# A change to a kernel

A Trainium2 kernel in Tile. Each change is traced through the code before it is run; then its result is given, and at the end why.

## The inputs

From the reference program:

~~~python
D_MODEL = 1024
BATCH = 1
SEQ = 256
DEPTH = 1
CHUNK = 64
Q_BLOCK = 2 * CHUNK
HEAD_DIM = 64
CONV_CH = 256
CONV_W = 3
SB_HEADS = 6
FOX_HEADS = 6
SB_DIM = SB_HEADS * HEAD_DIM
FOX_DIM = FOX_HEADS * HEAD_DIM
D_MIX = CONV_CH + SB_DIM + FOX_DIM
D_IN = 3 * CONV_CH + 3 * SB_DIM + 3 * FOX_DIM + FOX_HEADS
N_MOD = 6
N_EXPERTS = 32
TOP_K = 4
D_EXPERT = D_MODEL
SWIGLU_ALPHA = 1.702
SWIGLU_LIMIT = 7.0
EPS = 1e-6
kernel_name = 'hybrid_conv_stickbreak_fox_moe_adaln'
_drawn_inputs = setup_inputs
def setup_inputs(seed: int = 0) -> dict:
    key = jax.random.key(seed)
    ks = jax.random.split(key, 24)
    nrm = jax.random.normal
    f32 = jnp.float32
    L, D, E = DEPTH, D_MODEL, N_EXPERTS
    return {
        'x': nrm(ks[0], (BATCH, SEQ, D), f32),
        'c': nrm(ks[1], (BATCH, D), f32),
        'norm1_g': 1.0 + 0.05 * nrm(ks[2], (L, D), f32),
        'w_ada': 0.5 * D ** -0.5 * nrm(ks[3], (L, D, N_MOD * D), f32),
        'b_ada': 0.02 * nrm(ks[4], (L, N_MOD * D), f32),
        'w_in': D ** -0.5 * nrm(ks[5], (L, D, D_IN), f32),
        'conv_w': CONV_W ** -0.5 * nrm(ks[6], (L, CONV_W, CONV_CH), f32),
        'sb_q_g': 1.0 + 0.05 * nrm(ks[7], (L, HEAD_DIM), f32),
        'sb_k_g': 1.0 + 0.05 * nrm(ks[8], (L, HEAD_DIM), f32),
        'fox_q_g': 1.0 + 0.05 * nrm(ks[9], (L, HEAD_DIM), f32),
        'fox_k_g': 1.0 + 0.05 * nrm(ks[10], (L, HEAD_DIM), f32),
        'fox_f_b': 2.0 + 0.5 * nrm(ks[11], (L, FOX_HEADS), f32),
        'out_norm_g': 1.0 + 0.05 * nrm(ks[12], (L, D_MIX), f32),
        'w_out': D_MIX ** -0.5 * nrm(ks[13], (L, D_MIX, D), f32),
        'norm2_g': 1.0 + 0.05 * nrm(ks[14], (L, D), f32),
        'router_w': D ** -0.5 * nrm(ks[15], (L, D, E), f32),
        'router_b': 0.01 * nrm(ks[16], (L, E), f32),
        'w_mlp1': D ** -0.5 * nrm(ks[17], (L, E, D, 2 * D_EXPERT), f32),
        'b_mlp1': 0.01 * nrm(ks[18], (L, E, 2 * D_EXPERT), f32),
        'w_mlp2': D_EXPERT ** -0.5 * nrm(ks[19], (L, E, D_EXPERT, D), f32),
        'b_mlp2': 0.01 * nrm(ks[20], (L, E, D), f32),
    }
def setup_inputs(seed=0):
    import zlib
    import numpy as np
    out = dict(_drawn_inputs(seed))
    spreads = {}
    factors = {'sb_q_g': 5.896,
     'sb_k_g': 6.644,
     'fox_q_g': 6.262,
     'fox_k_g': 5.046,
     'router_b': 3.484,
     'b_mlp1': 28.214,
     'b_mlp2': 34.867}
    for name, (base, spread) in spreads.items():
        noise = np.random.default_rng([zlib.crc32(name.encode()), seed]).standard_normal(out[name].shape)
        drawn = base * np.exp(spread * noise) if base else spread * noise
        out[name] = __import__('jax').numpy.asarray(drawn.astype(out[name].dtype))
    for name, factor in factors.items():
        out[name] = (out[name] * factor).astype(out[name].dtype)
    return out
~~~

## The kernel

This version passes the check below.

~~~python
import itertools
from contextlib import ExitStack, contextmanager, nullcontext
import concourse.bass as bass
import concourse.tile as tile
from concourse import mybir
from concourse.masks import make_identity
from concourse._compat import with_exitstack
F32 = mybir.dt.float32
F32R = mybir.dt.float32r
BF16 = mybir.dt.bfloat16
I32 = mybir.dt.int32
U32 = mybir.dt.uint32
AF = mybir.ActivationFunctionType
ALU = mybir.AluOpType
AX = mybir.AxisListType
PSUM = bass.MemoryType.PSUM
P = 128
D = 1024
KD = D // P
S = 256
NT = S // P
NE = 32
TOPK = 4
HD = 64
EPS = 1e-6
BIG = -1.0e30
CH = 2048
KINDS = {"l": 7, "h": 8, "x": 2, "c": 3}
RING = "llllccchhhhhhxhhlllx"
CAP = 64
MORE = ((64, 32), (96, 64), (160, 64), (224, 32))
C_C, C_N1, C_N2, C_ON, C_CW, C_G = 0, 8, 16, 24, 32, 38
C_FB, C_RB, C_BC = 42, 48, 80
NP1 = 128
def bcast(ap, n):
    return ap.rearrange("p (a o) -> p a o", o=1).to_broadcast([ap.shape[0], ap.shape[1], n])
@with_exitstack
def trunk(ctx: ExitStack, tc: tile.TileContext, x_d, p1_d, p2_d, be_d, ada_d, win_d, wout_d, w1_d, w2_d, out_d):
    nc = tc.nc
    const = ctx.enter_context(tc.tile_pool(name="const", bufs=1))
    ring = ctx.enter_context(tc.tile_pool(name="ring", bufs=2))
    tmp = ctx.enter_context(tc.tile_pool(name="tmp", bufs=2))
    sm = ctx.enter_context(tc.tile_pool(name="sm", bufs=2))
    psA = ctx.enter_context(tc.tile_pool(name="psA", bufs=2, space=PSUM))
    psB = ctx.enter_context(tc.tile_pool(name="psB", bufs=2, space=PSUM))
    def big(kind, name):
        return ring.tile([P, CH], F32, tag=kind, bufs=KINDS[kind], name=name)
    def t2k(name, dtype=F32):
        return tmp.tile([P, 512], dtype, tag="t2", name=name)
    def t4o(name):
        return tmp.tile([P, 1024], F32, tag="o", bufs=1, name=name)
    def t1k(name, tag="aT"):
        return sm.tile([P, 256], F32, tag=tag, name=name)
    def pa(name):
        return psA.tile([P, 2, 512], F32, tag="A", name=name)
    def pj(name):
        return psB.tile([P, 512], F32, tag="J", name=name)
    def pb(name):
        return psB.tile([P, 512], F32, tag="B", name=name)
    last = []
    def mm(out, lhsT, rhs, start, stop):
        last[:] = [nc.tensor.matmul(out, lhsT, rhs, start=start, stop=stop, skip_group_check=True).ins]
    def turn(out, in_):
        last[:] = [nc.tensor.transpose(out, in_, ident).ins]
    def queue(*stages):
        for stage in stages:
            with tc.issue_after(last[0]) if last else nullcontext():
                stage()
    def mm3(out, lhsT, rhs, start, stop):
        for i, j in ((0, 0), (0, 1), (1, 0)):
            mm(out, lhsT[i].bitcast(F32R), rhs[j].bitcast(F32R), start and i + j == 0, stop and i == 1)
    def load(src, name, p=P, kind="l"):
        t = big(kind, name)[0:p, 0:src.shape[1]]
        nc.sync.dma_start(t, src)
        return t
    def split(t, name):
        hi, lo = big("h", f"{name}h"), big("h", f"{name}l")
        for i in range(2):
            cs = slice(i * CH // 2, (i + 1) * CH // 2)
            nc.scalar.copy(hi[:, cs].bitcast(F32R), t[:, cs])
            nc.vector.tensor_tensor(lo[:, cs].bitcast(F32R), t[:, cs], hi[:, cs], op=ALU.subtract)
        return hi, lo
    def view(pair, pattern, **kw):
        return tuple(t.rearrange(pattern, **kw) for t in pair)
    nc.scalar.preload_act_table_set("natural_log_exp_and_others")
    p1 = sm.tile([P, NP1], F32, tag="ox", name="p1")
    nc.scalar.dma_start(p1, p1_d)
    xr = const.tile([P, NT, D], F32, name="xr")
    nc.sync.dma_start(xr, x_d.rearrange("(t p) d -> p t d", p=P))
    fw, rw = t1k("fw"), t1k("rw")
    ident = const.tile([P, P], F32, name="ident")
    make_identity(nc, ident)
    one = const.tile([P, 1], F32, name="one")
    nc.vector.memset(one, 1.0)
    masks = big("c", "masks").rearrange("p (n c) -> p n c", c=P)
    nones, LT, NGE, zero, BD = (masks[:, i, :] for i in range(5))
    ONGT = masks[:, 5:7, :]
    NSB = masks[:, 7:10, :]
    NFX = masks[:, 10:13, :]
    ones = ONGT[:, 0, :]
    nc.vector.memset(ones, 1.0)
    nc.vector.memset(nones, -1.0)
    nc.vector.memset(zero, 0.0)
    def keep(out, src, fill, sign, op):
        nc.gpsimd.affine_select(out=out, in_=src, compare_op=op, fill=fill, base=0,
                                pattern=[[-sign, P]], channel_multiplier=sign)
    LE = sm.tile([P, P], F32, tag="ox", name="LE")
    keep(LE, ones, 0.0, -1, ALU.is_ge)
    keep(LT, ones, 0.0, -1, ALU.is_gt)
    keep(NGE, nones, 0.0, 1, ALU.is_ge)
    keep(ONGT[:, 1, :], ones, 0.0, 1, ALU.is_gt)
    GT = ONGT[:, 1, :]
    for t, sign, op in ((NSB, -1, ALU.is_gt), (NFX, 1, ALU.is_ge)):
        nc.vector.memset(t[:, 1, :], 0.0)
        for b in (0, 2):
            keep(t[:, b, :], zero, BIG, sign, op)
    nc.vector.memset(BD, 0.0)
    nc.vector.memset(BD[0:64, 0:64], 1.0)
    nc.vector.memset(BD[64:128, 64:128], 1.0)
    SELE = const.tile([P, NE], F32, name="SELE")
    for j in range(4):
        r = slice(32 * j, 32 * j + 32)
        nc.vector.tensor_copy(SELE[r, :], ident[r, r])
    SEL6 = SELE[:, 0:6]
    slots = const.tile([P, CAP + 32], F32, name="slots")
    iote = const.tile([P, NE], F32, name="iote")
    for t, base in ((slots, 1), (iote, 0)):
        n = t.shape[1]
        ints = t2k(f"iota{base}", I32)[:, 0:n]
        nc.gpsimd.iota(ints, pattern=[[1, n]], base=base, channel_multiplier=0)
        nc.vector.tensor_copy(t, ints)
    epsc = const.tile([P, 1], F32, name="epsc")
    nc.vector.memset(epsc, EPS)
    def rsqrt_mean(out, in_, n):
        nc.scalar.activation(out, in_, AF.Ln, scale=1.0 / n, bias=epsc)
        nc.scalar.activation(out, out, AF.Exp, scale=-0.5)
    hT2 = tuple(big("c", f"hT{i}").rearrange("p (k s) -> p k s", k=KD) for i in "hl")
    xn = big("x", "xn").rearrange("p (t d) -> p t d", t=NT)
    hT = big("x", "hT").rearrange("p (k s) -> p k s", k=KD)
    qkSB = big("x", "qkSB")
    v = big("x", "v").rearrange("p (t n) -> p t n", t=NT)
    ada, win, wout = {}, {}, {}
    order = "a0 a4 w0 a1 w6 a5 a2 a6 a3 a7 p0 w1 w7 p1 w2 w3 a8 a12 w4 a9 a16 w5 a10 a13 w8 a11 a17 w9 a14 a18 w10 a20 a15 w11 a19 a21 a22 a23 o1 o2 o3"
    for name in order.split():
        kind, c = name[0], int(name[1:])
        if kind == "p":
            nc.sync.dma_start((fw, rw)[c], p2_d[c])
        else:
            tiles, src = {"a": (ada, ada_d), "w": (win, win_d), "o": (wout, wout_d)}[kind]
            tiles[c] = load(src[c], name)
    be = const.tile([P, 768], F32, name="be")
    nc.sync.dma_start(be, be_d)
    silu = const.tile([P, KD], F32, name="silu")
    nc.scalar.activation(silu, p1[:, C_C:C_C + KD], AF.Exp, scale=-1.0)
    nc.vector.tensor_scalar(silu, silu, 1.0, None, op0=ALU.add)
    nc.vector.reciprocal(silu, silu)
    nc.vector.tensor_mul(silu, silu, p1[:, C_C:C_C + KD])
    silu_row = t4o("silurow")
    ps = pa("silurow").rearrange("p b n -> p (b n)")
    for k in range(KD):
        mm(ps[:, k * P:(k + 1) * P], silu[:, k:k + 1].to_broadcast([P, P]), ident, True, True)
    nc.scalar.copy(silu_row[:, 0:512], ps[:, 0:512])
    nc.vector.tensor_copy(silu_row[:, 512:D], ps[:, 512:D])
    mods = const.tile([P, 6, KD], F32, name="mods")
    bada = p1[:, C_BC:C_BC + 48].rearrange("p (m k) -> p m k", m=6)
    def mod(m, c):
        w = ada[4 * m + c].rearrange("p (i k) -> p i k", i=2)
        for i in range(2):
            k = 2 * c + i
            nc.vector.scalar_tensor_tensor(w[:, i], w[:, i], 1.0, silu_row, op0=ALU.mult, op1=ALU.mult,
                                           accum_out=mods[:, m, k:k + 1])
    def biased(m, n, c):
        cs = slice(2 * c, 2 * c + 2)
        nc.vector.tensor_tensor(mods[:, m:m + n, cs], mods[:, m:m + n, cs], bada[:, m:m + n, cs], op=ALU.add)
    def shift_scale(m, c, gain):
        biased(m, 2, c)
        cs = slice(2 * c, 2 * c + 2)
        nc.vector.scalar_tensor_tensor(mods[:, m + 1, cs], mods[:, m + 1, cs], 1.0, p1[:, gain + 2 * c:gain + 2 * c + 2],
                                       op0=ALU.add, op1=ALU.mult)
    def on_rows(ps, m, c):
        for i in range(2):
            mm(ps[:, i * P:(i + 1) * P], mods[:, m, 2 * c + i:2 * c + i + 1].to_broadcast([P, P]), ident, True, True)
    xn2 = const.tile([P, NT, D], F32, name="xn2")
    scratch = itertools.cycle((xn2[:, 0, :], xn2[:, 1, :]))
    for t in range(NT):
        ss = sm.tile([P, 1], F32, tag="ss", name=f"n1ss{t}")
        nc.scalar.activation(xn2[:, t, :], xr[:, t, :], AF.Square, accum_out=ss)
        rsqrt_mean(ss, ss, D)
        nc.vector.tensor_scalar(xn[:, t, :], xr[:, t, :], ss, None, op0=ALU.mult)
    t1, s1 = mods[:, 0, :], mods[:, 1, :]
    turned1 = {}
    def turn1(c):
        turned1[c] = pb(f"hTps{c}").rearrange("p (k s) -> p k s", k=2)
        for i in range(2):
            for t in range(NT):
                k = 2 * c + i
                turn(turned1[c][:, i, t * P:(t + 1) * P], xn[:, t, k * P:(k + 1) * P])
    def ada1(c):
        for m in range(2):
            mod(m, c)
        shift_scale(0, c, C_N1)
    def modulated1(c):
        for i in range(2):
            k = 2 * c + i
            tr = turned1[c][:, i, :]
            nc.vector.tensor_scalar(hT[:, k, :], tr, s1[:, k:k + 1], t1[:, k:k + 1], op0=ALU.mult, op1=ALU.add)
            nc.scalar.copy(hT2[0][:, k, :].bitcast(F32R), hT[:, k, :])
            nc.vector.tensor_tensor(hT2[1][:, k, :].bitcast(F32R), hT[:, k, :], hT2[0][:, k, :], op=ALU.subtract)
    gains = const.tile([P, 4], F32, name="gains")
    nc.vector.tensor_copy(gains, p1[:, C_G:C_G + 4])
    for j in (0, 2):
        nc.vector.tensor_scalar(gains[:, j:j + 1], p1[:, C_G + j:C_G + j + 1], HD ** -0.5, None, op0=ALU.mult)
    class Proj:
        def __init__(self, c, ps=None):
            self.c, self.ps = c, pj(f"pr{c}") if ps is None else ps
            self.w = view(split(win[c], f"win{c}"), "p (k n) -> p k n", k=KD)
            self.k = 0
        def steps(self, n=KD):
            a, b = (hT2, self.w) if 6 <= self.c <= 8 else (self.w, hT2)
            for k in range(self.k, self.k + n):
                for j in range(2):
                    mm3(self.ps[:, j * S:(j + 1) * S], [x[:, k, j * P:(j + 1) * P] for x in a], [x[:, k, :] for x in b],
                        k == 0 and j == 0, k == KD - 1)
            self.k += n
            return self.ps
    def proj(c):
        return Proj(c).steps()
    def v_cols(ps, c):
        at = (c - 6) * S
        nc.scalar.copy(v[:, :, at:at + S], ps.rearrange("p (t n) -> p t n", t=NT))
    def qk_norm(ps, i):
        sq = t2k(f"qksq{i}")
        nc.scalar.activation(sq, ps, AF.Square)
        ps2 = pb(f"qkss{i}")
        mm(ps2, BD, sq, True, True)
        rsqrt_mean(sq, ps2, HD)
        mixer, pair = i // 3, i % 3
        for j in range(2):
            nc.vector.scalar_tensor_tensor(qk[mixer][:, 2 * pair + j, :], ps[:, j * S:(j + 1) * S],
                                           gains[:, 2 * mixer + j:2 * mixer + j + 1],
                                           sq[:, j * S:(j + 1) * S], op0=ALU.mult, op1=ALU.mult)
    def two(t):
        return t[:, 0:768].rearrange("p (h s) -> p h s", h=2), t[:, 1024:1792].rearrange("p (h s) -> p h s", h=2)
    def sb_scores(pair):
        q, k = qk[0][:, 2 * pair, :], qk[0][:, 2 * pair + 1, :]
        ps = pa(f"sb{pair}")
        for blk in range(2):
            for j in range(2):
                r = slice(64 * j, 64 * j + 64)
                if blk == 0:
                    mm(ps[:, j, 0:256], k[r, 0:P], q[r, :], True, False)
                else:
                    mm(ps[:, j, 256:384], k[r, P:S], q[r, P:S], False, True)
        z = ps[:, :, 0:384]
        e, r = two(big("h", f"sbt{pair}"))
        nc.scalar.activation(e, z, AF.Abs)
        nc.scalar.activation(e, e, AF.Exp, scale=-1.0)
        nc.scalar.activation(e, e, AF.Ln, bias=1.0)
        nc.vector.scalar_tensor_tensor(r, z, 0.0, e, op0=ALU.max, op1=ALU.add)
        for b in (0, 2):
            blk_ = r[:, :, b * P:(b + 1) * P]
            nc.vector.tensor_mul(blk_, blk_, LT.rearrange("p (o s) -> p o s", o=1).to_broadcast([P, 2, P]))
        return ps, e, r
    def sb_weights(ps, e, r):
        for j in range(2):
            mm(ps[:, j, 0:384], NGE, r[:, j, :], False, False)
            mm(ps[:, j, P:S], nones, r[:, j, 256:384], False, True)
        for j in range(2):
            nc.vector.tensor_tensor(e[:, j, :], ps[:, j, 0:384], NSB.rearrange("p b s -> p (b s)"), op=ALU.add)
        nc.scalar.activation(e, e, AF.Exp)
        return e
    def values(w, chunk):
        ps = pb(f"pv{chunk}")
        head = 2 * (chunk - 2)
        for t in range(NT):
            for j in range(2):
                o = ps[64 * j:64 * j + 64, 0:256] if t == 0 else ps[64 * j:64 * j + 64, P:S]
                rhs = w[:, j, 0:256] if t == 0 else w[:, j, 256:384]
                mm(o, v[:, t, (head + j) * HD:(head + j + 1) * HD], rhs, t == 0, t == 1)
        sq = next(scratch)
        nc.scalar.copy(sq[:, 512:512 + S], ps[:, 0:S])
        nc.scalar.activation(sq[:, 0:S], sq[:, 512:512 + S], AF.Square)
        return sq
    def head_norm(sq, chunk):
        ps = pb(f"hnps{chunk}")
        mm(ps[:, 0:S], BD, sq[:, 0:S], True, True)
        rsqrt_mean(sq[:, 256:256 + S], ps[:, 0:S], HD)
        nc.vector.scalar_tensor_tensor(yT[:, chunk, :], sq[:, 512:512 + S], p1[:, C_ON + chunk:C_ON + chunk + 1],
                                       sq[:, 256:256 + S], op0=ALU.mult, op1=ALU.mult)
    logf = const.tile([P, NT, 6], F32, name="logf")
    def forget_gate():
        ps = pb("flog")
        for h in range(2):
            for j in range(4):
                k = 2 * j + h
                mm(ps[32 * j:32 * j + 32, :S], fw[:, 32 * k:32 * k + 32], hT[:, k, :], h == 0, h == 1)
        part = sm.tile([P, 256], F32, tag="part", name="flogp")
        nc.scalar.copy(part, ps[:, :S])
        ps = pb("flogt")
        for t in range(NT):
            mm(ps[:, 8 * t:8 * t + 6], part[:, t * P:(t + 1) * P], SEL6, True, True)
        f = sm.tile([P, NT, 6], F32, tag="f", name="f")
        g = sm.tile([P, NT, 6], F32, tag="f", name="g")
        nc.vector.tensor_tensor(f, ps[:, 0:16].rearrange("p (t n) -> p t n", t=NT)[:, :, 0:6],
                                p1[:, C_FB:C_FB + 6].rearrange("p (o n) -> p o n", o=1).to_broadcast([P, NT, 6]),
                                op=ALU.add)
        nc.scalar.activation(g, f, AF.Abs)
        nc.scalar.activation(g, g, AF.Exp, scale=-1.0)
        nc.scalar.activation(g, g, AF.Ln, bias=1.0)
        nc.vector.scalar_tensor_tensor(logf, f, 0.0, g, op0=ALU.min, op1=ALU.subtract)
    def fox_scores(pair):
        q, k = qk[1][:, 2 * pair, :], qk[1][:, 2 * pair + 1, :]
        tt = big("h", f"fxt{pair}")
        fa = tt[:, 0:512].rearrange("p (j t s) -> p j t s", j=2, t=2)
        w = tt[:, 1024:1792].rearrange("p (h s) -> p h s", h=2)
        for j in range(2):
            for t in range(NT):
                nc.scalar.activation(fa[:, j, t, :], LE, AF.Copy, scale=logf[:, t, 2 * pair + j:2 * pair + j + 1])
        ps = pa(f"fx{pair}")
        for blk in range(2):
            for j in range(2):
                r = slice(64 * j, 64 * j + 64)
                if blk == 0:
                    mm(ps[:, j, 0:P], q[r, 0:P], k[r, 0:P], True, False)
                else:
                    mm(ps[:, j, P:384], q[r, P:S], k[r, :], False, False)
        for j in range(2):
            h = 2 * pair + j
            mm(ps[:, j, 0:P], fa[:, j, 0, :], GT, False, False)
            mm(ps[:, j, P:S], logf[:, 0, h:h + 1].to_broadcast([P, P]), GT, False, False)
            mm(ps[:, j, P:384], fa[:, j, 1, :], ONGT.rearrange("p b s -> p (b s)"), False, True)
        st = sm.tile([P, 2, 3, 2], F32, tag="st", name=f"st{pair}")
        for j in range(2):
            nc.vector.tensor_tensor(w[:, j, :], ps[:, j, 0:384], NFX.rearrange("p b s -> p (b s)"), op=ALU.add)
            for b, cols in ((0, slice(0, P)), (1, slice(P, 384))):
                nc.vector.tensor_reduce(st[:, j, 0, b:b + 1], w[:, j, cols], axis=AX.X, op=ALU.max)
            nc.vector.tensor_scalar(st[:, j, 0, :], st[:, j, 0, :], -1.0, None, op0=ALU.mult)
            for b, cols in ((0, slice(0, P)), (1, slice(P, 384))):
                nc.scalar.activation(w[:, j, cols], w[:, j, cols], AF.Exp, bias=st[:, j, 0, b:b + 1],
                                     accum_out=st[:, j, 1, b:b + 1])
            nc.vector.reciprocal(st[:, j, 2, :], st[:, j, 1, :])
            for b, cols in ((0, slice(0, P)), (1, slice(P, 384))):
                nc.scalar.activation(w[:, j, cols], w[:, j, cols], AF.Copy, scale=st[:, j, 2, b:b + 1])
        return tt, w
    def fox_weights(tt, w, pair):
        ps = pa(f"fxT{pair}")
        wT = tt[:, 0:768].rearrange("p (h s) -> p h s", h=2)
        for j in range(2):
            for b in range(3):
                turn(ps[:, j, b * P:(b + 1) * P], w[:, j, b * P:(b + 1) * P])
        nc.scalar.copy(wT, ps[:, :, 0:384])
        return wT
    def conv_taps(ps, b):
        tt = next(scratch)
        nc.scalar.copy(tt[:, 0:S], ps[:, 0:S])
        vp = tt[:, 256:256 + S + 2]
        nc.vector.memset(vp[:, 0:2], 0.0)
        nc.vector.tensor_mul(vp[:, 2:], tt[:, 0:S], ps[:, S:2 * S])
        cw = p1[:, C_CW + 3 * b:C_CW + 3 * b + 3]
        y = sm.tile([P, S], F32, tag="part", name=f"cy{b}")
        nc.vector.tensor_scalar(y, vp[:, 0:S], cw[:, 0:1], None, op0=ALU.mult)
        nc.vector.scalar_tensor_tensor(y, vp[:, 1:S + 1], cw[:, 1:2], y, op0=ALU.mult, op1=ALU.add)
        nc.vector.scalar_tensor_tensor(y, vp[:, 2:S + 2], cw[:, 2:3], y, op0=ALU.mult, op1=ALU.add)
        return y
    def conv_out(ps, y, b):
        sq = next(scratch)
        nc.vector.tensor_mul(sq[:, 512:512 + S], y, ps[:, b * S:(b + 1) * S])
        nc.scalar.activation(sq[:, 0:S], sq[:, 512:512 + S], AF.Square)
        return sq
    g1 = sm.tile([P, D], F32, tag="xg", bufs=1, name="g1")
    g2 = const.tile([P, 512], F32, name="g2")
    t2, s2 = mods[:, 3, :], mods[:, 4, :]
    def gate_row(m, c):
        ps = pb(f"row{m}{c}")[:, 0:256]
        on_rows(ps, m, c)
        if m == 2:
            nc.scalar.copy(g1[:, 256 * c:256 * c + 256], ps)
        else:
            r = slice(0, 64) if c < 2 else slice(64, 128)
            nc.scalar.copy(g2[r, 256 * (c % 2):256 * (c % 2) + 256], ps[r, :])
    def gate_cols(m, c):
        mod(m, c)
        biased(m, 1, c)
    ops = {}
    def out_proj(t, ks, first=False, last=False, ns=(0, 1)):
        if t not in ops:
            ops[t] = pa(f"op{t}")
        ps = ops[t]
        for i, k in enumerate(ks):
            for n in ns:
                mm(ps[:, n, :], yT[:, k, t * P:(t + 1) * P], wout[k // 2][:, k % 2 * D + n * 512:k % 2 * D + (n + 1) * 512],
                   first and i == 0, last and i == len(ks) - 1)
    two_ps = pa("pr17")
    early = {}
    def begin(c, ps=None):
        early[c] = Proj(c, ps)
    def steps(c, n=KD):
        early[c].steps(n - early[c].k)
    queue(lambda: turn1(0),
          lambda: ada1(0),
          lambda: begin(0),
          lambda: turn1(1),
          lambda: modulated1(0),
          lambda: ada1(1),
          lambda: modulated1(1),
          lambda: begin(6),
          lambda: steps(0, 4),
          lambda: turn1(2),
          lambda: ada1(2),
          lambda: turn1(3),
          lambda: steps(6, 4),
          lambda: modulated1(2),
          lambda: ada1(3),
          lambda: steps(0, 6),
          lambda: modulated1(3),
          lambda: steps(6, 6),
          lambda: begin(1, two_ps[:, 0, :]),
          lambda: steps(1, 6),
          lambda: steps(0),
          lambda: steps(6),
          lambda: steps(1),
          lambda: begin(7, two_ps[:, 1, :]),
          lambda: steps(7))
    qk = [t.rearrange("p (i s) -> p i s", s=S) for t in (qkSB, big("h", "qkFX"))]
    yT = big("h", "yT").rearrange("p (k s) -> p k s", k=KD)
    for t in (qk[1], yT):
        nc.vector.tensor_copy(t[:, 0, 0:1], one)
    forget_gate()
    qk_norm(early[0].ps, 0)
    v_cols(early[6].ps, 6)
    qk_norm(early[1].ps, 1)
    v_cols(early[7].ps, 7)
    wout[0] = load(wout_d[0], "o0", kind="x")
    a2 = proj(2)
    s0 = sb_scores(0)
    gate_cols(2, 0)
    mod(3, 0)
    a3 = proj(3)
    s1_ = sb_scores(1)
    qk_norm(a2, 2)
    gate_row(2, 0)
    gate_cols(2, 1)
    w0 = sb_weights(*s0)
    mod(4, 0)
    a4 = proj(4)
    qk_norm(a3, 3)
    d0 = values(w0, 2)
    gate_row(2, 1)
    gate_cols(2, 2)
    shift_scale(3, 0, C_N2)
    w1 = sb_weights(*s1_)
    s2_ = sb_scores(2)
    mod(3, 1)
    a5 = proj(5)
    head_norm(d0, 2)
    qk_norm(a4, 4)
    d1 = values(w1, 3)
    f0 = fox_scores(0)
    gate_row(2, 2)
    gate_cols(2, 3)
    w2 = sb_weights(*s2_)
    mod(4, 1)
    a8 = proj(8)
    head_norm(d1, 3)
    qk_norm(a5, 5)
    v_cols(a8, 8)
    d2 = values(w2, 4)
    gate_row(2, 3)
    shift_scale(3, 1, C_N2)
    f1 = fox_scores(1)
    x0 = fox_weights(*f0, 0)
    mod(3, 2)
    a9 = proj(9)
    head_norm(d2, 4)
    d3 = values(x0, 5)
    y0 = conv_taps(a9, 0)
    f2 = fox_scores(2)
    x1 = fox_weights(*f1, 1)
    mod(4, 2)
    gate_cols(5, 0)
    a10 = proj(10)
    head_norm(d3, 5)
    d4 = values(x1, 6)
    y1 = conv_taps(a10, 1)
    shift_scale(3, 2, C_N2)
    gate_cols(5, 1)
    x2 = fox_weights(*f2, 2)
    mod(3, 3)
    a11 = proj(11)
    head_norm(d4, 6)
    d5 = values(x2, 7)
    gate_cols(5, 2)
    d6 = conv_out(a11, y0, 0)
    mod(4, 3)
    out_proj(0, (2, 3), first=True)
    head_norm(d5, 7)
    head_norm(d6, 0)
    gate_cols(5, 3)
    d7 = conv_out(a11, y1, 1)
    out_proj(0, (4, 5))
    head_norm(d7, 1)
    shift_scale(3, 3, C_N2)
    out_proj(0, (6, 7, 0, 1), last=True)
    weight = const.tile([P, NT, NE], F32, name="gate")
    ss2 = const.tile([P, NT, 2], F32, name="ss2")
    def residual(t, n):
        cs = slice(512 * n, 512 * n + 512)
        y = t2k(f"n2j{t}{n}")
        nc.vector.tensor_mul(y, ops[t][:, n, :], g1[:, cs])
        nc.vector.tensor_add(xr[:, t, cs], xr[:, t, cs], y)
        nc.scalar.activation(y, xr[:, t, cs], AF.Square, accum_out=ss2[:, t, n:n + 1])
    rstd2 = const.tile([P, NT], F32, name="rstd2")
    def norm2(t):
        r = rstd2[:, t:t + 1]
        nc.vector.tensor_add(r, ss2[:, t, 0:1], ss2[:, t, 1:2])
        rsqrt_mean(r, r, D)
        nc.scalar.activation(xn2[:, t, 0:512], xr[:, t, 0:512], AF.Copy, scale=r)
        nc.vector.tensor_scalar(xn2[:, t, 512:D], xr[:, t, 512:D], r, None, op0=ALU.mult)
    h2T = {}
    def turned2(t):
        h2T[t] = (sm.tile([P, D], F32, tag="xg", bufs=1, name="h2T") if t else t4o("h2T0")).rearrange("p (k s) -> p k s", k=KD)
        for b in range(2):
            ps = pb(f"h2ps{t}{b}")
            for i in range(4):
                k = 4 * b + i
                turn(ps[:, i * P:(i + 1) * P], xr[:, t, k * P:(k + 1) * P])
            o = h2T[t][:, 4 * b:4 * b + 4, :]
            ps = ps.rearrange("p (k s) -> p k s", k=4)
            if b:
                nc.vector.tensor_copy(o, ps)
            else:
                nc.scalar.copy(o, ps)
    logits = {}
    lg, mask, gi, top, idx, idf, tw, rs = [], [], [], [], [], [], [], []
    def router_tiles():
        all_ = t4o("router")
        at = 0
        for out, n in ((lg, NE), (mask, NE), (gi, NE), (top, 8), (idx, 8), (idf, 8), (tw, 8), (rs, 3)):
            for t in range(NT):
                out.append(all_[:, at:at + n])
                at += n
    def logit(t):
        ps = pb(f"lg{t}")
        for h in range(2):
            for j in range(4):
                k = 4 * h + j
                mm(ps[32 * j:32 * j + 32, 0:P], rw[:, NE * k:NE * (k + 1)], h2T[t][:, k, :], h == 0, h == 1)
        part = sm.tile([P, 256], F32, tag="part", name=f"lgp{t}")
        nc.scalar.copy(part[:, 0:P], ps[:, 0:P])
        logits[t] = part
    def route(t):
        ps = pb(f"lgt{t}")
        mm(ps[:, 0:NE], logits[t][:, 0:P], SELE, True, True)
        nc.vector.scalar_tensor_tensor(lg[t], ps[:, 0:NE], rstd2[:, t:t + 1], rc, op0=ALU.mult, op1=ALU.add)
        nc.vector.max(top[t], lg[t])
        nc.vector.max_index(idx[t].bitcast(U32), top[t], lg[t])
        nc.vector.tensor_copy(idf[t], idx[t].bitcast(U32))
        for i in range(TOPK):
            which = idf[t][:, i:i + 1]
            if i == 0:
                nc.vector.tensor_scalar(mask[t], iote, which, None, op0=ALU.is_equal)
            else:
                nc.vector.scalar_tensor_tensor(mask[t], iote, which, mask[t], op0=ALU.is_equal, op1=ALU.add)
    def gates(t):
        nc.vector.tensor_scalar(rs[t][:, 0:1], top[t][:, 0:1], -1.0, None, op0=ALU.mult)
        nc.scalar.activation(tw[t][:, 0:TOPK], top[t][:, 0:TOPK], AF.Exp, bias=rs[t][:, 0:1],
                             accum_out=rs[t][:, 1:2])
        nc.vector.reciprocal(rs[t][:, 2:3], rs[t][:, 1:2])
        nc.vector.tensor_scalar(tw[t][:, 0:TOPK], tw[t][:, 0:TOPK], rs[t][:, 2:3], None, op0=ALU.mult)
        for i in range(TOPK):
            which = idf[t][:, i:i + 1]
            w = tw[t][:, i:i + 1]
            if i == 0:
                nc.vector.tensor_scalar(weight[:, t, :], iote, which, w, op0=ALU.is_equal, op1=ALU.mult)
            else:
                nc.vector.tensor_scalar(gi[t], iote, which, w, op0=ALU.is_equal, op1=ALU.mult)
                nc.vector.tensor_add(weight[:, t, :], weight[:, t, :], gi[t])
    rc = const.tile([P, NE], F32, name="rc")
    rwk = rw.rearrange("p (k n) -> p k n", k=KD)
    part = t1k("rcp", "part")
    nc.vector.tensor_tensor(part.rearrange("p (k n) -> p k n", k=KD), rwk, bcast(t2, NE), op=ALU.mult)
    nc.vector.tensor_reduce(rc, part.rearrange("p (k n) -> p n k", k=KD), axis=AX.X, op=ALU.add)
    ps = pb("rc")
    mm(ps[:, 0:NE], one.to_broadcast([P, P]), rc, True, True)
    nc.vector.tensor_tensor(rc, ps[:, 0:NE], p1[:, C_RB:C_RB + NE], op=ALU.add)
    nc.vector.tensor_tensor(rwk, rwk, bcast(s2, NE), op=ALU.mult)
    for n in range(2):
        residual(0, n)
    pos = const.tile([P, NT, NE], F32, name="pos")
    def place(t):
        ps = pb(f"pos{t}")[:, 0:NE]
        if t:
            mm(ps, one.to_broadcast([P, P]), mask[0], True, False)
        mm(ps, LE, mask[t], t == 0, True)
        nc.vector.tensor_tensor(pos[:, t, :], ps, mask[t], op=ALU.mult)
    def onehot(oh, base, m, es, pos):
        at = slots[:, base:base + m].rearrange("p (o c) -> p o c", o=1).to_broadcast([P, len(es), m])
        nc.vector.tensor_tensor(oh, at, bcast(pos[:, es[0]:es[0] + len(es)], m), op=ALU.is_equal)
    def gather(ps, oh, t, w):
        for k in range(KD):
            mm(ps[:, k * w:(k + 1) * w], xn2[:, t, k * P:(k + 1) * P], oh.rearrange("p e c -> p (e c)"),
               t == 0 and k * w % 512 == 0, t == NT - 1)
    def modulated2(xg, ps, w):
        for k in range(KD):
            o = xg[:, k].rearrange("p e c -> p (e c)")
            if k % 2:
                nc.vector.tensor_scalar(o, ps[:, k * w:(k + 1) * w], s2[:, k:k + 1], t2[:, k:k + 1],
                                        op0=ALU.mult, op1=ALU.add)
            else:
                nc.scalar.activation(o, ps[:, k * w:(k + 1) * w], AF.Identity, scale=s2[:, k:k + 1], bias=t2[:, k:k + 1])
    def slots_first(sc, og, name):
        ps = pb(f"og{name}")
        for t in range(NT):
            turn(ps[:, t * P:(t + 1) * P], og[:, t].rearrange("p e c -> p (e c)"))
        nc.scalar.copy(sc, ps[:, 0:S])
    ready = {}
    class Prepare:
        def __init__(self, e):
            self.e = e
            self.oh = sm.tile([P, NT, 2, CAP], F32, tag="part", name=f"oh{e}")
            self.ps = pa(f"xg{e}").rearrange("p b m -> p (b m)")
        def half(self, t):
            onehot(self.oh[:, t], 0, CAP, [self.e, self.e + 1], pos[:, t])
            gather(self.ps, self.oh[:, t], t, 2 * CAP)
        def rest(self):
            e = self.e
            xg = sm.tile([P, KD, 2, CAP], F32, tag="xg", bufs=1, name=f"xg{e}")
            modulated2(xg, self.ps, 2 * CAP)
            og = sm.tile([P, NT, 2, CAP], F32, tag="part", name=f"og{e}")
            ox = sm.tile([P, NT, 2, 32], F32, tag="ox", name=f"ox{e}")
            sc = sm.tile([P, S], F32, tag="sc", name=f"sc{e}")
            for t in range(NT):
                if e == 0:
                    gates(t)
                onehot(ox[:, t], CAP, 32, [e, e + 1], pos[:, t])
                nc.vector.tensor_tensor(og[:, t], self.oh[:, t], bcast(weight[:, t, e:e + 2], CAP), op=ALU.mult)
            slots_first(sc, og, e)
            for i in range(2):
                ready[e + i] = xg[:, :, i, :], sc, ox[:, :, i, :]
    def prepare(e):
        p = Prepare(e)
        for t in range(NT):
            p.half(t)
        p.rest()
    out_proj(1, range(KD), True, True, (0,))
    turned2(0)
    norm2(0)
    residual(1, 0)
    out_proj(1, range(0, 4), True, False, (1,))
    logit(0)
    router_tiles()
    route(0)
    out_proj(1, range(4, KD), False, True, (1,))
    residual(1, 1)
    p0 = Prepare(0)
    queue(lambda: place(0), lambda: gate_row(5, 0), lambda: turned2(1), lambda: norm2(1), lambda: logit(1), lambda: route(1), lambda: p0.half(0), lambda: gate_row(5, 1), lambda: place(1), lambda: gate_row(5, 2), lambda: p0.half(1), lambda: gate_row(5, 3))
    ps = pb("cnt")
    for t in range(NT):
        mm(ps[0:1, 0:NE], one, mask[t], t == 0, t == NT - 1)
    cnt = const.tile([1, NE], I32, name="cnt")
    p0.rest()
    nc.vector.tensor_copy(cnt, ps[0:1, 0:NE])
    w1s, w2s = {}, {}
    todo = [(e, i) for e in range(NE) for i in range(12)]
    def prefetch(n):
        for _ in range(min(n, len(todo))):
            e, i = todo.pop(0)
            t = big(RING[(12 * e + i) % len(RING)], f"we{e}_{i}")
            nc.sync.dma_start(t, w1_d[e, i] if i < 8 else w2_d[e, i - 8])
            (w1s if i < 8 else w2s).setdefault(e, []).append(t)
    prefetch(len(RING))
    def expert_row(e, j, m):
        return ident[:, 4 * e + j:4 * e + j + 1].to_broadcast([P, m])
    def first(u, e, G, xg, m, name, a=None):
        n = 512 * m // P
        c = P // m // 2
        out = [u[m * q:m * q + m, 0:2 * n].rearrange("p (s n) -> p s n", s=2) for q in range(P // m)]
        for q, o in enumerate(out):
            b = be[:, 0:512].rearrange("p (s c n) -> p c s n", s=2, c=c)
            mm(o, expert_row(e, 2 * G + q // c, m), b[:, q % c], True, False)
        for k in range(KD):
            w = w1s[e][4 * G + k // 2][:, k % 2 * D:(k % 2 + 1) * D].rearrange("p (h s c n) -> p h c s n", h=2, s=2, c=c)
            for q, o in enumerate(out):
                mm(o, xg[:, k], w[:, q // c, q % c], False, k == KD - 1)
        t = t2k(f"sw{name}")
        gl, sg = t[:, 0:n], t[:, n:2 * n]
        if a is None:
            a = t1k(f"a{name}", "partp")
        ln = a[:, 0:n]
        nc.vector.tensor_scalar(gl, u[:, 0:n], 7.0, None, op0=ALU.min)
        nc.scalar.activation(sg, gl, AF.Sigmoid, scale=1.702)
        nc.vector.tensor_scalar(ln, u[:, n:2 * n], 7.0, -7.0, op0=ALU.min, op1=ALU.max)
        nc.vector.scalar_tensor_tensor(ln, ln, 1.0, gl, op0=ALU.add, op1=ALU.mult)
        nc.vector.tensor_mul(ln, ln, sg)
        return ln
    def turned(ln, m, aT, name):
        n = 512 * m // P
        ps = pb(f"aT{name}")
        for j in range(n // P):
            turn(ps[:, j * P:(j + 1) * P], ln[:, j * P:(j + 1) * P])
        nc.scalar.copy(aT.rearrange("p j s -> p (j s)"), ps[:, 0:n])
    def second(ps, e, G, aT, m):
        n = D * m // P
        if G == 0:
            for j in range(4):
                q, at = j * 256 // n, j * 256 % n
                mm(ps[m * q:m * q + m, at:at + 256], expert_row(e, j, m), be[:, 512:768], at == 0, False)
        jobs = []
        k = 4 * G
        for q in range(P // m):
            for j in range(n // 2 // P):
                jobs.append((aT[:, j, m * q:m * q + m], w2s[e][k // 2][:, k % 2 * D:(k % 2 + 1) * D]))
                k += 1
        for i, (lhsT, w) in enumerate(jobs):
            for q in range(P // m):
                mm(ps[m * q:m * q + m, 0:n], lhsT, w[:, q * n:(q + 1) * n], False, G == 1 and i == len(jobs) - 1)
    def scatter(o, sc, name):
        for t in range(NT):
            y = pa(f"y{name}_{t}")
            for h in range(2):
                mm(y[:, h, :], sc[:, t * P:(t + 1) * P], o[:, h * 512:h * 512 + 512], True, True)
            nc.vector.tensor_add(xr[:, t, :], xr[:, t, :], y.rearrange("p h m -> p (h m)"))
    def gather32(xg, oh, name):
        ps = pb(f"xg{name}")[:, 0:256]
        for t in range(NT):
            x = xn2[:, t, :].rearrange("p (k q i) -> p q k i", k=KD, q=4)
            for q in range(4):
                mm(ps[32 * q:32 * q + 32, :].rearrange("p (k i) -> p k i", k=KD), oh[:, t], x[:, q], t == 0, t == 1)
        nc.vector.transpose(xg.rearrange("p k c -> p (k c)"), ps)
        nc.vector.tensor_tensor(xg, xg, bcast(s2, 32), op=ALU.mult)
        nc.vector.tensor_tensor(xg, xg, bcast(t2, 32), op=ALU.add)
    def more(e, a, aT, base, m):
        name = f"{e}_{base}"
        n, c = D * m // P, P // m
        xg = t2k(f"xg{name}")[:, 0:KD * m].rearrange("p (k c) -> p k c", k=KD)
        og, sc = (t1k(f"{x}{name}", "part") for x in ("og", "sc"))
        og = og.rearrange("p (t e c) -> p t e c", t=NT, e=c)
        if base == CAP:
            oh = ready[e][2]
        else:
            oh = a[:, 0:NT * m].rearrange("p (t e c) -> p t e c", t=NT, e=1)
            past = sm.tile([P, NT, 1], F32, tag="past", bufs=1, name=f"past{name}")
            nc.vector.tensor_scalar(past, pos[:, :, e:e + 1], float(base), None, op0=ALU.subtract)
            for t in range(NT):
                onehot(oh[:, t], 0, m, [0], past[:, t])
            oh = oh[:, :, 0, :]
        if m == 32:
            gather32(xg, oh, name)
        else:
            ps = pa(f"xg{name}").rearrange("p b m -> p (b m)")
            for t in range(NT):
                gather(ps, oh[:, t].rearrange("p (e c) -> p e c", e=1), t, m)
            modulated2(xg.rearrange("p k (e c) -> p k e c", e=1), ps, m)
        for t in range(NT):
            nc.vector.tensor_scalar(og[:, t], oh[:, t:t + 1, :].to_broadcast([P, c, m]), weight[:, t, e:e + 1], None, op0=ALU.mult)
        slots_first(sc, og, name)
        us = pa(f"u{name}")
        ps = pa(f"o{name}")[:, 0, :]
        half = [slice(n // 2 * G % 256, n // 2 * G % 256 + n // 2) for G in range(2)]
        def inner_columns(G):
            first(us[:, G, :], e, G, xg, m, f"{name}_{G}", a[:, half[G]])
        def result(G):
            x = aT[:, half[G]].rearrange("p (j s) -> p j s", s=P)
            turned(a[:, half[G]], m, x, f"{name}_{G}")
            second(ps, e, G, x, m)
        inner_columns(0)
        if m == 32:
            inner_columns(1)
            result(0)
        else:
            result(0)
            inner_columns(1)
        result(1)
        o = t2k(f"o{name}")[:, 0:n]
        if c == 2:
            nc.vector.tensor_mul(o, ps[:, 0:n], g2)
        else:
            for q in range(c):
                r = slice(m * q, m * q + m)
                nc.vector.tensor_mul(o[r, :], ps[r, 0:n], g2[r, q % 2 * n:q % 2 * n + n])
        for t in range(NT):
            for i in range(c // 2):
                y = pa(f"y{name}_{t}{i}")
                for h in range(2):
                    r = slice(m * (2 * i + h), m * (2 * i + h) + m)
                    mm(y[:, h, 0:n], sc[r, t * P:(t + 1) * P], o[r, :], True, True)
                x = xr[:, t, 2 * i * n:2 * (i + 1) * n].rearrange("p (h n) -> p h n", h=2)
                nc.vector.tensor_add(x, x, y[:, :, 0:n])
    def if_more(n_e, e, a, aT, blocks=MORE):
        with tc.If(n_e > blocks[0][0]):
            more(e, a, aT, *blocks[0])
            if blocks[1:]:
                if_more(n_e, e, a, aT, blocks[1:])
    def overflow(e):
        n_e = nc.values_load(cnt[0:1, e:e + 1], min_val=0, max_val=S)
        if_more(n_e, e, t1k(f"am{e}", "partp"), t1k(f"aTm{e}"))
    @contextmanager
    def behind_branch():
        traced = nc.cur_bb.bb.instructions
        n, branch = len(traced), traced[-1].name
        yield
        for i in traced[n:]:
            if i.engine == mybir.EngineType.PE:
                tc.add_manual_dep(i, branch, mybir.DependencyInfo(mybir.DependencyClass.NoSync, mybir.DependencyReason.DATA))
    late = None
    for e in range(NE):
        if e:
            prefetch(4)
        xg, sc, _ = ready[e]
        aT = [t1k(f"aT{e}_{G}").rearrange("p (j s) -> p j s", j=2) for G in range(2)]
        if e == 0:
            overflow(e)
        with tc.issue_after(last[0]) if e else behind_branch():
            a = first(pj(f"u{e}_0"), e, 0, xg, CAP, f"{e}_0")
        if late:
            scatter(*late)
        turned(a, CAP, aT[0], f"{e}_0")
        a = first(pj(f"u{e}_1"), e, 1, xg, CAP, f"{e}_1")
        if e % 2 and e + 1 < NE:
            prepare(e + 1)
        ps = pj(f"o{e}")
        second(ps, e, 0, aT[0], CAP)
        if e:
            overflow(e)
        prefetch(8)
        turned(a, CAP, aT[1], f"{e}_1")
        second(ps, e, 1, aT[1], CAP)
        if e % 2 == 0:
            o = t4o(f"o{e}")
        for h in range(2):
            r = slice(64 * h, 64 * h + 64)
            nc.vector.tensor_mul(o[64 * (e % 2):64 * (e % 2) + 64, 512 * h:512 * h + 512], ps[r, :], g2[r, :])
        late = (o, sc, str(e)) if e % 2 else None
        del w1s[e], w2s[e]
    o, sc, _ = late
    ys = [pa(f"y{t}") for t in range(NT)]
    for h in range(2):
        cs = slice(512 * h, 512 * h + 512)
        for t in range(NT):
            mm(ys[t][:, h, :], sc[:, t * P:(t + 1) * P], o[:, cs], True, True)
            nc.vector.tensor_add(xr[:, t, cs], xr[:, t, cs], ys[t][:, h, :])
            (nc.sync, nc.scalar)[t].dma_start(out_d[t * P:(t + 1) * P, cs], xr[:, t, cs])
def _layout(inp):
    import numpy as np
    f = {k: np.asarray(v) for k, v in inp.items()}
    def cols(v, n=P):
        return v.reshape(-1, n).T
    def rows(v, n):
        return np.broadcast_to(v.reshape(1, -1), (P, n))
    w_in = f["w_in"][0]
    twice = lambda v: np.concatenate([v, v]).reshape(P, 1)
    fw = np.concatenate([w_in[:, 3072:], np.zeros((D, 26), np.float32)], axis=1)
    fw = fw.reshape(KD, P, 32).transpose(1, 0, 2).reshape(P, KD * 32)
    p1 = np.concatenate([
        cols(f["c"][0]), cols(f["norm1_g"][0]), cols(f["norm2_g"][0]), cols(f["out_norm_g"][0]),
        f["conv_w"][0].reshape(3, 2, P).transpose(2, 1, 0).reshape(P, 6),
        twice(f["sb_q_g"][0]), twice(f["sb_k_g"][0]), twice(f["fox_q_g"][0]), twice(f["fox_k_g"][0]),
        rows(f["fox_f_b"][0], 6), rows(f["router_b"][0], NE),
        cols(f["b_ada"][0]),
    ], axis=1)
    b1 = f["b_mlp1"][0].reshape(NE, 4, 256, 2).transpose(0, 1, 3, 2).reshape(NE * 4, 512)
    be = np.concatenate([b1, f["b_mlp2"][0].reshape(NE * 4, 256)], axis=1)
    rw = f["router_w"][0].reshape(KD, P, NE).transpose(1, 0, 2).reshape(P, KD * NE)
    w1 = f["w_mlp1"][0].reshape(NE, KD // 2, 2, P, 2, 2, 256, 2)
    w1 = w1.transpose(0, 4, 1, 3, 2, 5, 7, 6).reshape(NE, 8, P, CH)
    pick = []
    for m in range(2):
        q0 = 768 + m * 1152
        for pr in range(3):
            pick += [(q0 + 128 * pr, 128), (q0 + 384 + 128 * pr, 128)]
    pick += [(768 + 768, 384), (1920 + 768, 384)]
    pick += [(256, 128), (512, 128), (384, 128), (640, 128), (0, 256)]
    win = np.concatenate([w_in[:, a:a + n] for a, n in pick], axis=1)
    def blocks(w, n):
        return w.reshape(KD, P, -1, n).transpose(2, 1, 0, 3).reshape(-1, P, KD * n)
    return {
        "x": f["x"][0], "p1": p1, "p2": np.stack([fw, rw]), "be": be,
        "ada": f["w_ada"][0].reshape(D, 24, 2, P).transpose(1, 3, 2, 0).reshape(24, P, CH), "win": blocks(win, 256),
        "wout": f["w_out"][0].reshape(4, 2, P, D).transpose(0, 2, 1, 3).reshape(4, P, CH),
        "w1": w1,
        "w2": f["w_mlp2"][0].reshape(NE, 4, 2, P, D).transpose(0, 1, 3, 2, 4).reshape(NE, 4, P, CH),
    }
def kernel(**inputs):
    import numpy as np
    import concourse.bacc as bacc
    from concourse.bass_utils import run_bass_kernel_spmd
    arrays = {f"in_{k}": np.ascontiguousarray(v) for k, v in _layout(inputs).items()}
    nc = bacc.Bacc("TRN2", target_bir_lowering=False, num_devices=1)
    args = [nc.dram_tensor(k, v.shape, mybir.dt.from_np(v.dtype), kind="ExternalInput").ap() for k, v in arrays.items()]
    args.append(nc.dram_tensor("out", (S, D), F32, kind="ExternalOutput").ap())
    with tile.TileContext(nc) as tc:
        trunk(tc, *args)
    r = run_bass_kernel_spmd(nc, [arrays], core_ids=[0])
    return r.results[0]["out"].reshape(1, S, D)
~~~

## The check

Each version is built for the chip and then run in the instruction-level simulator with its race detector on. The run must end, and the outputs must be finite and agree with the reference within bounds. A version can fail by a data race, a semaphore race, a deadlock, NaN or inf, wrong values, a read of memory that it has not written, or a refusal by the build. The simulator fills memory that was never written with NaN and refuses most reads of bytes that still belong to an earlier tile. Tile gives a tile its slot at its first write; tiles of one tag take their slots in the order in which the code first writes them, while other ready work may be reordered; a deadlock over slots is found when the kernel is built.

## Change 1, to the kernel above

~~~diff
--- before.py
+++ after.py
@@ -378,6 +378,8 @@
         else:
             r = slice(0, 64) if c < 2 else slice(64, 128)
             nc.scalar.copy(g2[r, 256 * (c % 2):256 * (c % 2) + 256], ps[r, :])
+            r = slice(32 * c, 32 * c + 32)
+            nc.vector.tensor_tensor(be[r, 512:768], be[r, 512:768], ps[r, :], op=ALU.mult)
     def gate_cols(m, c):
         mod(m, c)
         biased(m, 1, c)
@@ -659,6 +661,13 @@
         mm(ps[0:1, 0:NE], one, mask[t], t == 0, t == NT - 1)
     cnt = const.tile([1, NE], I32, name="cnt")
     p0.rest()
+    gateT = const.tile([P, S], F32, name="gateT")
+    for t in range(NT):
+        rep = sm.tile([P, 4, NE], F32, tag="part", name=f"gate4_{t}")
+        nc.vector.tensor_copy(rep, weight[:, t, :].rearrange("p (o n) -> p o n", o=1).to_broadcast([P, 4, NE]))
+        ps_ = pb(f"gateT{t}")[:, 0:P]
+        turn(ps_, rep.rearrange("p j n -> p (j n)"))
+        nc.scalar.copy(gateT[:, t * P:(t + 1) * P], ps_)
     nc.vector.tensor_copy(cnt, ps[0:1, 0:NE])
     w1s, w2s = {}, {}
     todo = [(e, i) for e in range(NE) for i in range(12)]
@@ -670,7 +679,8 @@
             (w1s if i < 8 else w2s).setdefault(e, []).append(t)
     prefetch(len(RING))
     def expert_row(e, j, m):
-        return ident[:, 4 * e + j:4 * e + j + 1].to_broadcast([P, m])
+        at = NE * j + e
+        return ident[:, at:at + 1].to_broadcast([P, m])
     def first(u, e, G, xg, m, name, a=None):
         n = 512 * m // P
         c = P // m // 2
@@ -701,10 +711,6 @@
         nc.scalar.copy(aT.rearrange("p j s -> p (j s)"), ps[:, 0:n])
     def second(ps, e, G, aT, m):
         n = D * m // P
-        if G == 0:
-            for j in range(4):
-                q, at = j * 256 // n, j * 256 % n
-                mm(ps[m * q:m * q + m, at:at + 256], expert_row(e, j, m), be[:, 512:768], at == 0, False)
         jobs = []
         k = 4 * G
         for q in range(P // m):
@@ -713,12 +719,20 @@
                 k += 1
         for i, (lhsT, w) in enumerate(jobs):
             for q in range(P // m):
-                mm(ps[m * q:m * q + m, 0:n], lhsT, w[:, q * n:(q + 1) * n], False, G == 1 and i == len(jobs) - 1)
-    def scatter(o, sc, name):
+                mm(ps[m * q:m * q + m, 0:n], lhsT, w[:, q * n:(q + 1) * n], G == 0 and i == 0, G == 1 and i == len(jobs) - 1)
+    def biases(y, t, i):
+        for h in range(2):
+            r = slice(NE * (2 * h + i), NE * (2 * h + i) + NE)
+            mm(y[:, h, 256 * i:256 * i + 256], gateT[r, t * P:(t + 1) * P], be[r, 512:768], i == 0, False)
+    def scatter(o, sc, name, bias=False):
         for t in range(NT):
             y = pa(f"y{name}_{t}")
+            if bias:
+                biases(y, t, 0)
             for h in range(2):
-                mm(y[:, h, :], sc[:, t * P:(t + 1) * P], o[:, h * 512:h * 512 + 512], True, True)
+                mm(y[:, h, :], sc[:, t * P:(t + 1) * P], o[:, h * 512:h * 512 + 512], not bias, True)
+            if bias:
+                biases(y, t, 1)
             nc.vector.tensor_add(xr[:, t, :], xr[:, t, :], y.rearrange("p h m -> p (h m)"))
     def gather32(xg, oh, name):
         ps = pb(f"xg{name}")[:, 0:256]
@@ -808,19 +822,20 @@
             prefetch(4)
         xg, sc, _ = ready[e]
         aT = [t1k(f"aT{e}_{G}").rearrange("p (j s) -> p j s", j=2) for G in range(2)]
-        if e == 0:
+        early = e < 2
+        if early:
             overflow(e)
-        with tc.issue_after(last[0]) if e else behind_branch():
+        with behind_branch() if early else tc.issue_after(last[0]):
             a = first(pj(f"u{e}_0"), e, 0, xg, CAP, f"{e}_0")
         if late:
-            scatter(*late)
+            scatter(*late, e == 2)
         turned(a, CAP, aT[0], f"{e}_0")
         a = first(pj(f"u{e}_1"), e, 1, xg, CAP, f"{e}_1")
         if e % 2 and e + 1 < NE:
             prepare(e + 1)
         ps = pj(f"o{e}")
         second(ps, e, 0, aT[0], CAP)
-        if e:
+        if not early:
             overflow(e)
         prefetch(8)
         turned(a, CAP, aT[1], f"{e}_1")
@@ -858,8 +873,8 @@
         rows(f["fox_f_b"][0], 6), rows(f["router_b"][0], NE),
         cols(f["b_ada"][0]),
     ], axis=1)
-    b1 = f["b_mlp1"][0].reshape(NE, 4, 256, 2).transpose(0, 1, 3, 2).reshape(NE * 4, 512)
-    be = np.concatenate([b1, f["b_mlp2"][0].reshape(NE * 4, 256)], axis=1)
+    b1 = f["b_mlp1"][0].reshape(NE, 4, 256, 2).transpose(1, 0, 3, 2).reshape(4 * NE, 512)
+    be = np.concatenate([b1, f["b_mlp2"][0].reshape(NE, 4, 256).transpose(1, 0, 2).reshape(4 * NE, 256)], axis=1)
     rw = f["router_w"][0].reshape(KD, P, NE).transpose(1, 0, 2).reshape(P, KD * NE)
     w1 = f["w_mlp1"][0].reshape(NE, KD // 2, 2, P, 2, 2, 256, 2)
     w1 = w1.transpose(0, 4, 1, 3, 2, 5, 7, 6).reshape(NE, 8, P, CH)
~~~

### Trace

1. Hunks in order.
- `gate_row`, m == 5: new VectorE multiply of `be[r, 512:768]` by `ps[r, :]` (tag B), r = 32c..32c+32.
- After `p0.rest()`: const `gateT` [128, 256]; two `rep` tiles (tag part, 2 slots); two `pb` tiles (tag B, 2 slots); `turn`, ScalarE copy.
- `expert_row`: column `NE * j + e`.
- `second`: bias matmuls removed; start flag `G == 0 and i == 0`.
- New `biases`; `scatter` gains `bias`; y is tag A.
- Expert loop: `overflow` comes first for e = 0 and 1; `scatter(*late, e == 2)`.
- `_layout`: rows of `b1` and `b_mlp2` in `be` become j*32+e.

2. Layout. `reshape(NE, 4, 256, 2).transpose(1, 0, 3, 2)` puts expert e, chunk j in row 32j+e. `first` selects `expert_row(e, 2 * G + q // c, m)`: e=0, j=0 gives column 0; e=5, j=2 gives 69; e=31, j=3 gives 127. Each picks the row the new layout fills.

3. New multiply in `gate_row(5, c)`. `on_rows` writes all 128 partitions of `ps` with gate columns 256c..256c+256; rows 32c..32c+32 of `be` hold bias chunk c. The indices agree. One PSUM input, one SBUF input, same start partition: legal on VectorE. ScalarE reads the same bank for `g2`; Tile orders two engines within one PSUM tile. `be` is written by `nc.sync.dma_start(be, be_d)` long before. Each c runs once.

4. New `pb` tiles against the open `cnt` tile. Tag B has `bufs=2`. Code order of first writes: `row53`, `cnt`, `og0` (in `slots_first` from `p0.rest()`), `gateT0`, `gateT1`. The tile `cnt` is read only at `nc.vector.tensor_copy(cnt, ps[0:1, 0:NE])`, traced after the new block. The new block names its tile `ps_`, so `ps` is still the count tile. Question: can `gateT0` wait for a slot for ever? Case one: it takes the slot of `og0`, freed after `nc.scalar.copy(sc, ps[:, 0:S])`; `gateT1` then takes the same slot after its copy. Case two: it needs the slot of `cnt`. That copy depends only on the two count matmuls on `mask[0]`, `mask[1]`, not on `gateT`, and ready work may be reordered ahead. No `issue_after` wraps the new block. Neither case forms a cycle.

5. Tag part, 2 slots. Order: `oh0`, `lgp1`, `og0`, `gate4_0`, `gate4_1`. `oh0` is last read by the multiply that writes `og[:, 1]`; `og0` is last read by the turns in `slots_first`. Both readers precede the new tiles and do not depend on them, so `gate4_0` and `gate4_1` get slots. `rep` is 512 bytes, under the tag's 1024. `weight[:, t, :]` is written by `gates(t)` inside `p0.rest()` with e == 0. The turn is [128,128] fp32; `gateT[32j+e, token]` = weight[token, e].

6. SBUF space. Pools are large, so the sum is formed in bytes per partition. ring: 20 × 8192 = 163840. tmp: t2 4096 + o 4096 = 8192. sm: aT 2048, ox 1024 (p1, LE 512; ox 2·2·32·4 = 512), part 2048, partp 2048, xg 4096, sc 2048, f 128, st 128, ss 64, past 32 = 13664. const, each padded to 32: xr 8192, xn2 8192, be 3072, g2 2048, ident 512, slots 384, gate 256, pos 256, mods 192, SELE 128, iote 128, rc 128, cnt 128, logf 64, and seven of 32 (one, epsc, silu, gains, ss2, rstd2 make six: 192) = 23872. Total 209568; with `gateT` 1024 it is 210592. The Trainium skill, "SBUF — State Buffer", gives about 208 KiB usable, 212992 bytes. About 2.4 KB remains; the figure is approximate.

7. `second` without bias. m = 64: n = 512, four jobs per G. G=0, i=0: q=0 starts partitions 0..63, q=1 starts 64..127, columns 0:512. The quadrants are disjoint, so the second start does not clear the first. m = 32: n = 256, four q on four quadrants, same reasoning. In `more`, `ps` is bank 0 of its own A tile, apart from `us`. The removed matmuls read `ident` and `be`; the remaining ones carry their own dependencies on `aT` and `w2s`.

8. `scatter` with bias, e = 2, t = 0. PE sequence on y:
- a: bank 0, columns 0:256, rows 0:32 of `gateT`/`be`, start;
- b: bank 1, columns 0:256, rows 64:96, start;
- c, d: banks 0, 1, columns 0:512, K = 128, no start;
- e: bank 0, columns 256:512, rows 32:64; f: bank 1, columns 256:512, rows 96:128.
Written-bits, by the Trainium skill, "PSUM — Partial Sum Buffer": a clears bank 0 on all four quadrants (M = 128) and sets columns 0:256. c adds on 0:256 and overwrites 256:512, setting those bits. e adds. No stale byte is read. Output chunk 2h+i lands at column 512h+256i, matching `xr`.

9. Row-tile collision? That page warns of two writes from different row tiles of one tiling mode into one bank. a and b are neighbours on different banks; so are e and f. a and e share bank 0 with different row tiles (0 and 32), separated by b, c, d; c and d use all 128 rows. The page says matmuls start and complete in program order, and the concurrency of small tiles comes from disjoint row groups, which c and d do not leave free. Could Tile move e before c? a, c, e write overlapping bytes pairwise (a with c, c with e), so write-after-write edges hold the order. Across t, y tiles are different slots, and VectorE's read lies between reuses. Start partitions 0, 64, 32, 96 are equal for both operands, and the Trainium skill, "TensorE: Matmul & The Clock Gate", allows those four. How the race detector judges a against e is not printed.

10. Values. Before: each routed token got weight × g2 × (y + b2). Now the bias term is the sum over e of weight[token, e] × b2[e] × g2, added once per t at e == 2, where `late` was set at e = 1. `weight` is zero for unchosen experts, and overflow tokens are covered too, since `more` no longer adds the bias. The sums agree.

11. `overflow(1)` moved. It traces a `tc.If` before `first` of e = 1. Live across it, among others: tag xg (`xg0`), tag o (`o0`), sc0, ox0, J tiles all finished or readable before the block. `aT1_0`, `aT1_1` are declared but unwritten, so hold no slot; `aTm1` needs a slot from `aT0_0`/`aT0_1`, whose readers are the `second` calls of e = 0, traced earlier. `am1` likewise on partp. `more(1)` reads all 12 weight tiles of expert 1. Stream indices: 20 at start, +8 in e = 0, +4 at e = 1: indices 0..31 are traced, expert 1 is 12..23, so `w1s[1]`, `w2s[1]` are complete. Indices 20..27 reuse slots of 0..7 (expert 0's w1), 28..31 those of 8..11 (expert 0's w2), all released by e = 0 work before the block. `ready[1][2]` is `ox0`, live until `prepare(4)`. `behind_branch` now follows `overflow` directly in both uses, so `traced[-1]` is taken at the same point. The name `early` rebinds a dict no longer used after the attention phase.

12. Weighing. No fault is certain on any schedule. Possible, in order met: SBUF space (about 2.4 KB margin), a slot cycle on tag B or around the moved `If`, and a bank conflict between a and e. The riskiest new access is `biases(y, t, 1)` into bank 0, closed by the full-row `mm(y[:, h, :], sc[...], o[...], not bias, True)` between the two row tiles. The version is expected to pass.

Verdict before the run: it passes the check (chance of passing: 72 in 100).

### Result

The version failed with a data race.

~~~text
PsumBankConflict: PSUM bank conflict (core 0): PE WRITE(y1_1_3180) and the earlier PE WRITE(y1_1_3180) both use PSUM bank 2, partitions 0-31, and nothing orders them: the earlier instruction is PE instruction #983 and engine PE is only synchronized with PE instructions through #960. PSUM collision: two Tensor Engine matmuls from different row tiles (stationary operands at SBUF partitions 0 and 32, tiling mode 32x128) write the same PSUM bank quadrant (partitions 0-127 and 0-127) without ordering. The PE array runs different row tiles of one tiling mode concurrently; on trn2 this is NRT error 1004 (PSUM_COLLISION) at 4 or more fp32 columns per matmul and silently wrong sums at 1-2 columns.
Prior Instruction I-3181 :  PE Matmult out=[dt.float32@y1_1_3180_set:[[1024, 128], [1, 256]]] in=[dt.float32@be_214_set+512:[[768, 32], [1, 256]], dt.float32@gateT_1641_set+128:[[256, 32], [1, 128]]] start_tensor_calc=True stop_tensor_calc=False tile_size=(32, 128) tile_position=(0, 0) 
Current Instruction I-3185 :  PE Matmult out=[dt.float32@y1_1_3180_set+256:[[1024, 128], [1, 256]]] in=[dt.float32@be_214_set+25088:[[768, 32], [1, 256]], dt.float32@gateT_1641_set+8320:[[256, 32], [1, 128]]] start_tensor_calc=False stop_tensor_calc=False tile_size=(32, 128) tile_position=(32, 0) 
~~~

## Trying a fix

Steps 9 and 12 name the pair: I-3181 is a, I-3185 is e, both for t = 1 in bank 2, row tiles 0 and 32, #983 beyond the synchronized #960. Queue order does not suffice. One row tile per bank between reads is required, hence separate scatters.

~~~diff
--- before.py
+++ after.py
@@ -724,14 +724,12 @@
         for h in range(2):
             r = slice(NE * (2 * h + i), NE * (2 * h + i) + NE)
-            mm(y[:, h, 256 * i:256 * i + 256], gateT[r, t * P:(t + 1) * P], be[r, 512:768], i == 0, False)
-    def scatter(o, sc, name, bias=False):
+            mm(y[:, h, 256 * i:256 * i + 256], gateT[r, t * P:(t + 1) * P], be[r, 512:768], True, False)
+    def scatter(o, sc, name, bias=None):
         for t in range(NT):
             y = pa(f"y{name}_{t}")
-            if bias:
-                biases(y, t, 0)
+            if bias is not None:
+                biases(y, t, bias)
             for h in range(2):
-                mm(y[:, h, :], sc[:, t * P:(t + 1) * P], o[:, h * 512:h * 512 + 512], not bias, True)
-            if bias:
-                biases(y, t, 1)
+                mm(y[:, h, :], sc[:, t * P:(t + 1) * P], o[:, h * 512:h * 512 + 512], bias is None, True)
             nc.vector.tensor_add(xr[:, t, :], xr[:, t, :], y.rearrange("p h m -> p (h m)"))
     def gather32(xg, oh, name):
@@ -829,5 +827,5 @@
             a = first(pj(f"u{e}_0"), e, 0, xg, CAP, f"{e}_0")
         if late:
-            scatter(*late, e == 2)
+            scatter(*late, {2: 0, 4: 1}.get(e))
         turned(a, CAP, aT[0], f"{e}_0")
         a = first(pj(f"u{e}_1"), e, 1, xg, CAP, f"{e}_1")
~~~

At e == 2 the banks see row tiles 0 and 64; at e == 4 they see 32 and 96. Each bank gets one narrow tile before VectorE reads it. The start clears the bank, so the full matmul adds on the biased 256 columns and overwrites the others. All four chunks are added once per t, with no new tile. A fault further on, near the moved branch, remains possible but seems less likely than a pass. Chance of passing: 86 in 100.

The patched version passed the check.

The run confirms that one row tile per bank in each `scatter` cures the fault: the two halves share no PSUM tile, and both still reach `xr`. It gives up adding the bias in one scatter. "One row tile per bank between reads is required" is too strong: full 128-row operands, a wait or separate PSUM tiles would also do. The patched version was not run on a chip.

## Why change 1 failed

The rule comes from the message and from the Trainium skill, "PSUM — Partial Sum Buffer": software must synchronise different row tiles that use one bank. Before the change the bias matmuls took all 128 rows of `ident` and `be`, so they had no such tiles.

On a chip a real overlap gives error 1004 at 4 or more fp32 columns per matmul, as here with 256, and silently wrong sums at 1-2 columns. Matmuls start and end in program order; whether full-row matmuls in between prevent the overlap was not run.

The trace in hindsight. Step 9 found the pair and closed it wrongly: "separated by b, c, d; c and d use all 128 rows". It took intervening full-row matmuls and program order as a barrier. The page cited in step 8 demands software synchronisation between row tiles; ordered starts and ends do not supply it. "write-after-write edges hold the order" gave queue order only. The printed `scatter` shows no wait between the two `biases` calls, and step 9 ended with the detector's view unknown, yet step 12 called the access "closed". The pair b and f (rows 64 and 96, bank 1) has the same shape and was not examined; the patched version separates it too.

Smaller errors: step 5 lists `oh0` before `lgp1`, but the queue runs `logit(1)`, which writes `lgp1`, before `p0.half(0)`, which first writes `oh0`; step 6 says "seven of 32" and counts six, 192 bytes; step 11 says `ox0` lives until `prepare(4)`, but `more(1)` is its last reader.

To carry over. When a change slices both matmul operands to fewer than 128 rows, list every pair of different row tiles of one tiling mode that write one PSUM bank and quadrant, adjacent or not. Accept a real wait or an explicit drain, separate PSUM tiles or banks, one common row tile or full 128-row operands as closing the pair, not other matmuls queued in between.
